# A change to a kernel

A Trainium2 kernel in raw Bass. Each change is traced through the code before it is run; then its result is given, and at the end why.

## The inputs

From the reference program:

~~~python
D_MODEL = 1024
BATCH = 1
SEQ = 256
DEPTH = 1
DEC_BATCH = 1
DEC_SEQ = 1024
PAST_LEN = 256
GRID_W = 64
D_ATT = 512
N_HEADS_ATT = 8
HEAD_DIM = 64
WIN_H = 8
WIN_W = 16
BAND_W = 2 * WIN_W
ATT_QBLOCK = 128
ATT_SCALE = HEAD_DIM ** -0.5
NEG_INF = -1e30
D_RG = 512
N_RG_BLOCKS = 8
RG_BLOCK = D_RG // N_RG_BLOCKS
CONV_W = 4
CONV_PAD_L = 2
CONV_PAD_R = 1
RG_C = 8.0
D_IN = 3 * D_ATT + 2 * D_RG
D_MIX = D_ATT + D_RG
N_KEYS = 128
N_EXPERTS = N_KEYS * N_KEYS
PEER_HEADS = 8
PEER_D_KEY = 256
PEER_D_HALF = PEER_D_KEY // 2
PEER_TOPK = 16
PEER_CHUNK = 128
RMS_EPS = 1e-6
kernel_name = "hybrid_natten_rglru_peer_diffusion_step"
_drawn_inputs = setup_inputs
def setup_inputs(seed: int = 0) -> dict:
    key = jax.random.key(seed)
    ks = jax.random.split(key, 26)
    nrm = lambda k, shape, s: jax.random.normal(k, shape, jnp.float32) * s
    lam_u = jax.random.uniform(ks[18], (DEPTH, 2, D_RG), jnp.float32, minval=0.9, maxval=0.999)
    return {
        "x_prompt": nrm(ks[0], (BATCH, SEQ, D_MODEL), 1.0),
        "x_sample": nrm(ks[1], (DEC_BATCH, DEC_SEQ, D_MODEL), 1.0),
        "c": nrm(ks[2], (DEC_BATCH, D_MODEL), 1.0),
        "cache_k": nrm(ks[3], (DEC_BATCH, DEPTH, PAST_LEN, N_HEADS_ATT, HEAD_DIM), 1.0),
        "cache_v": nrm(ks[4], (DEC_BATCH, DEPTH, PAST_LEN, N_HEADS_ATT, HEAD_DIM), 1.0),
        "state_rglru": nrm(ks[5], (DEC_BATCH, DEPTH, 2, D_RG), 0.5),
        "c_ctx": nrm(ks[6], (D_MODEL,), 1.0),
        "w_mod": nrm(ks[7], (DEPTH, D_MODEL, 6 * D_MODEL), 0.5 * D_MODEL ** -0.5),
        "b_mod": nrm(ks[8], (DEPTH, 6 * D_MODEL), 0.02),
        "norm_mix_w": 1.0 + nrm(ks[9], (DEPTH, D_MODEL), 0.02),
        "w_in": nrm(ks[10], (DEPTH, D_MODEL, D_IN), D_MODEL ** -0.5),
        "rpb": nrm(ks[11], (DEPTH, N_HEADS_ATT, 2 * WIN_H - 1, 2 * WIN_W - 1), 0.1),
        "conv_w": nrm(ks[12], (DEPTH, CONV_W, D_RG), CONV_W ** -0.5),
        "conv_b": nrm(ks[13], (DEPTH, D_RG), 0.02),
        "rg_w_a": nrm(ks[14], (DEPTH, 2, N_RG_BLOCKS, RG_BLOCK, RG_BLOCK), RG_BLOCK ** -0.5),
        "rg_b_a": nrm(ks[15], (DEPTH, 2, D_RG), 0.02),
        "rg_w_i": nrm(ks[16], (DEPTH, 2, N_RG_BLOCKS, RG_BLOCK, RG_BLOCK), RG_BLOCK ** -0.5),
        "rg_b_i": nrm(ks[17], (DEPTH, 2, D_RG), 0.02),
        "rg_lambda": jnp.log(lam_u) - jnp.log1p(-lam_u),
        "w_out": nrm(ks[19], (DEPTH, D_MIX, D_MODEL), D_MIX ** -0.5),
        "norm_ffn_w": 1.0 + nrm(ks[20], (DEPTH, D_MODEL), 0.02),
        "peer_w_q": nrm(ks[21], (DEPTH, D_MODEL, PEER_HEADS * PEER_D_KEY), D_MODEL ** -0.5),
        "peer_sub_keys": nrm(ks[22], (DEPTH, 2, N_KEYS, PEER_D_HALF), PEER_D_HALF ** -0.5),
        "peer_u": nrm(ks[23], (DEPTH, N_EXPERTS, D_MODEL), D_MODEL ** -0.5),
        "peer_v": nrm(ks[24], (DEPTH, N_EXPERTS, D_MODEL), 0.5),
        "norm_f_w": 1.0 + nrm(ks[25], (D_MODEL,), 0.02),
    }
def setup_inputs(seed=0):
    import zlib
    import numpy as np
    out = dict(_drawn_inputs(seed))
    spreads = {}
    factors = {'cache_k': 3.426,
     'cache_v': 2.861,
     'state_rglru': 6.07,
     'norm_mix_w': 2.859,
     'rpb': 8.0,
     'rg_b_a': 8.0,
     'rg_b_i': 6.837,
     'norm_ffn_w': 4.646,
     'norm_f_w': 2.803}
    for name, (base, spread) in spreads.items():
        noise = np.random.default_rng([zlib.crc32(name.encode()), seed]).standard_normal(out[name].shape)
        drawn = base * np.exp(spread * noise) if base else spread * noise
        out[name] = __import__('jax').numpy.asarray(drawn.astype(out[name].dtype))
    for name, factor in factors.items():
        out[name] = (out[name] * factor).astype(out[name].dtype)
    return out
~~~

## The kernel

This version passes the check below. Parts that the changes do not touch are left out, as marked.

~~~python
import itertools
from contextlib import ExitStack
from dataclasses import dataclass
import numpy as np
import concourse.bass as bass
from concourse import mybir
FP32 = mybir.dt.float32
FP32R = mybir.dt.float32r
BF16 = mybir.dt.bfloat16
U32 = mybir.dt.uint32
I32 = mybir.dt.int32
ALU = mybir.AluOpType
# ... lines 13 to 15 left out
D = 1024
KD = D // P
# ... lines 18 to 21 left out
DENSE_TILES = 4
GATHER_TILES = TILES - DENSE_TILES
CONTEXT_GATHER = 2
PLACE_DOTS = 32
# ... lines 26 to 34 left out
N_KEYS = 128
PEER_HEADS = 8
TOPK = 16
SLOTS = PEER_HEADS * TOPK
# ... lines 39 to 59 left out
        self.engine, self.semaphore, self.n = engine, semaphore, 0
# ... lines 61 to 82 left out
    def sem(self, name):
        semaphore = self.stack.enter_context(self.nc.semaphore(f"{self.stage}_{name}"))
        self.semaphores.append(semaphore)
        return semaphore
# ... lines 87 to 91 left out
        for semaphore in self.semaphores:
# ... lines 93 to 277 left out
        last = nc.tensor.matmul(row_ps[g * MOD_ROWS:(g + 1) * MOD_ROWS, :], keep["silu"][:, k, :], slab(k),
                                start=(k < 4), stop=(k >= 4), tile_position=(0, g * MOD_ROWS))
# ... lines 280 to 295 left out
KEY_RING = 4
# ... lines 297 to 300 left out
class Ahead:
    def __init__(self, keep, signals):
        self.row_in = [signals.sem(f"ahead_in{n}") for n in range(KEY_RING)]
        self.dots = signals.sem("ahead_dots")
# ... lines 305 to 309 left out
class Edge:
    def __init__(self, scope, signals):
        self.u_raw = scope.sb("u_raw", [P, 2, KD, P])
        self.u_id = scope.sb("u_id", [P, 2, KEYS_PER_ROUND], I32)
        self.dot = scope.sb("dot", [P, 2, KEYS_PER_ROUND])
        self.act_row = scope.sb("act_row", [P, SLOTS])
        self.h2_in = signals.sem("edge_h2_in")
        self.late_row = [self.u_raw[:, n, :, :].rearrange("p k n -> p (k n)") for n in range(LATE_RING - 4)]
        self.late_in = [signals.sem(f"edge_late_in{n}") for n in range(LATE_RING)]
# ... lines 319 to 324 stand in the diff
    if n >= KEY_RING:
        pool.wait_ge(ahead.dots, n - KEY_RING + 1)
    nc.gpsimd.indirect_dma_start(
        out=ahead.row[:, n % KEY_RING, :], out_offset=None, in_=io["u_rows"],
        in_offset=bass.IndirectOffsetOnAxis(ap=ahead.keep["expert_id"].cut(n, n + 1), axis=0))\
      .then_inc(ahead.row_in[n % KEY_RING], 16)
def key_dot(nc, ahead, dve, n):
    row = ahead.row[:, n % KEY_RING, :]
    dve.wait_ge(ahead.row_in[n % KEY_RING], 16 * (n // KEY_RING) + 16)
    nc.vector.tensor_tensor_reduce(out=row, in0=row, in1=ahead.x[:, n // SLOTS - ahead.first, :], scale=1.0, scalar=0.0,
                                   op0=ALU.mult, op1=ALU.add, accum_out=ahead.keep["dot"][:, n:n + 1])\
      .then_inc(ahead.dots, 1)
VALUE_GROUPS = 3
LATE_GROUPS = 14
class Values:
    GROUPS = P // 4
    def __init__(self, scope, signals, out, last_row):
# ... lines 342 to 348 left out
        self.row_in = [signals.sem(f"val_row_in{n}") for n in range(VALUE_GROUPS)]
        self.zeroed = signals.sem("val_zeroed")
        self.factor_ready = signals.sem("val_factor_ready")
        self.turned = signals.sem("val_turned")
        self.spread_ready = signals.sem("val_spread_ready")
        self.done = signals.sem("val_done")
        self.out_ready = signals.sem("val_out_ready")
        self.stored = signals.sem("val_stored")
# ... lines 357 to 365 left out
def factor_spread(nc, val, act, k, ps):
    act.wait_ge(val.turned, k + 1)
    act.wait_ge(val.zeroed, 1)
# ... lines 369 to 398 left out
def values_store(val, sp, k, target):
    sp.wait_ge(val.out_ready, k + 1)
    sp.dma_start(target.rearrange("p (k n) -> p k n", k=4), val.out).then_inc(val.stored, 16)
# ... lines 402 to 407 left out
class Early:
    def __init__(self, signals, name, k_ctx=None, first_bank=None):
# ... lines 410 to 412 left out
        self.slab_in = [[signals.sem(f"{name}_slab_in{b}{n}") for n in range(2)] for b in range(self.count)]
        self.k_in = signals.sem(f"{name}_k_in")
# ... lines 415 to 428 left out
def projection_and_rg_lru(nc, io, keep, g, hT, fused, v, early, ahead=None, units=(), spare=None, front=None):
    w_mod = io["w_mod"].rearrange("(j p) n -> p j n", p=P)
    context = g is CTX
    NT, TILES_G, CH = g.tokens, g.tiles, g.chunks
    C = len(CH)
# ... lines 434 to 438 left out
    RING = 2 * C
    with Scope(nc, f"proj_{g.name}") as s:
# ... lines 441 to 539 left out
        def _(pe):
# ... lines 541 to 588 left out
            for slot in range(SLOTS_PER_SLAB):
                gate_products(RG_TILES - 1, slot)
                for u in v_units(slot):
# ... lines 592 to 596 left out
                    else:
                        pe.wait_ge(v_taken, u - RING + 1)
# ... lines 599 to 683 left out
        def _(dve):
# ... lines 685 to 687 left out
            z, acc, z2, tmp = [work[:, n, :, :] for n in range(4)]
# ... lines 689 to 707 left out
            def dots(count):
# ... lines 709 to 735 left out
            def tile(ct, is_last):
# ... lines 737 to 759 left out
                if context:
                    edge = (NT - 1, 0)
# ... lines 762 to 783 left out
def attention(nc, io, keep, g, fused, v, catT, early, ahead=None, units=()):
# ... lines 785 to 798 left out
    with Scope(nc, f"att_{g.name}") as s:
# ... lines 800 to 816 left out
        v_in = s.sem("v_in")
        bias_in = [s.sem(f"bias_in{n}") for n in range(PAIRS)]
        bias_ready = s.sem("bias_ready")
        zeroed = s.sem("zeroed")
# ... lines 821 to 825 left out
        o_made = s.sem("o_made")
# ... lines 827 to 836 left out
        if not context:
            @block.sync
            def _(sp):
                for q in range(PAIRS):
# ... lines 841 to 843 left out
                    if q == 0:
                        sp.dma_start(v_ctx[:, :, :], io["v_ctx"].rearrange("l p n -> p l n")).then_inc(v_in, 16)
# ... lines 846 to 863 left out
        def _(pe):
# ... lines 865 to 889 left out
            def weigh(i):
                n, j = STEPS[i]
                _, key0, _, width, _ = QUERIES[n]
                pe.wait_ge(probT_ready, 2 * i + 2)
                if i:
                    pe.wait_ge(placed, i)
                chunks = parts(width)
                for c, (at, w) in enumerate(chunks):
                    for half in range(2):
                        cut = slice((2 * j + half) * HD, (2 * j + half + 1) * HD)
                        if at < width:
                            values = v[0:w, at // P + key0 // P, cut]
                        else:
                            values = v[:, at // P, cut] if context else v_ctx[:, (at - width) // P, cut]
                        last = nc.tensor.matmul(o_ps[64 * half:64 * half + 64, 0:P], values,
                                                probT[0:w, (2 * i + half) % TURNED, c, :],
                                                start=(c == 0), stop=(c == len(chunks) - 1))
                last.then_inc(o_made, 1)
# ... lines 908 to 921 left out
            for i in range(len(STEPS)):
# ... lines 923 to 928 left out
                if i == 1 and not context:
                    pe.wait_ge(v_in, 16)
# ... lines 931 to 935 left out
        def _(act):
# ... lines 937 to 943 left out
            def move(i, half):
                n, j = STEPS[i]
                h, width = 2 * i + half, QUERIES[n][3]
                keys = parts(width)
                act.wait_ge(prob_turned, h + 1)
                if i >= 2:
                    act.wait_ge(o_made, i - 1)
# ... lines 951 to 972 left out
        def _(dve):
            nc.vector.memset(zeros[:, :], 0.0).then_inc(zeroed, 1)
# ... lines 975 to 977 left out
            def dots(i):
                for _ in range(DOTS * (i + 1) // len(STEPS) - DOTS * i // len(STEPS)):
                    key_dot(nc, ahead, dve, dots_left.pop(0))
            def lowest(i):
# ... lines 982 to 985 left out
                if i == 0:
                    dve.wait_ge(zeroed, 1)
                for half in range(2):
# ... lines 989 to 992 left out
                    target = low_ctx if width else low
# ... lines 994 to 1024 left out
            def place(i):
                n, j = STEPS[i]
                at = g.at + QUERIES[n][0] * P
                dve.wait_ge(o_made, i + 1)
# ... lines 1029 to 1040 left out
def out_projection(nc, io, keep, g, catT, scratch, ahead=None, units=(), queries=None):
# ... lines 1042 to 1044 left out
    with Scope(nc, f"out_{g.name}") as s:
# ... lines 1046 to 1084 left out
        def _(sp):
# ... lines 1086 to 1095 left out
            sp.dma_start(scratch["gate"][:, cnd, :], gate[1][:, :]).then_inc(gate_out, 16)
            if queries:
                queries.load(io, sp)
            for i in range(PAIRS):
                for j in range(2):
                    sp.wait_ge(x1_ready, 2 * i + j + 1)
                    sp.dma_start(scratch["x1"][g.first + 2 * i + j], x1[:, j, :]).then_inc(x1_out[j], 16)
                if i + 1 < PAIRS:
                    load_x(i + 1)
                if not context and 2 * i + 2 == DENSE_TILES + 2:
                    sp.wait_ge(h2_ready, DENSE_TILES)
                    sp.dma_start(scratch["h2T"], catT[:, :, 0:DENSE_TILES * P]).then_inc(h2_out, 16)
# ... lines 1108 to 1152 left out
        def _(act):
# ... lines 1154 to 1174 left out
            if queries:
                made = keep["dot"][:, 0:CONTEXT_GATHER * SLOTS]
                act.wait_ge(ahead.dots, CONTEXT_GATHER * SLOTS)
                nc.scalar.activation(made, made, ACT.Gelu).then_inc(queries.gelu_ready, 1)
        @block.vector
        def _(dve):
            nc.vector.memset(eps[:, :], EPS).then_inc(eps_ready, 1)
            dots_left = list(units)
            def dots(count):
# ... lines 1184 to 1235 left out
class Queries:
    def __init__(self, scope, signals):
# ... lines 1238 to 1240 left out
        self.slab_in = [signals.sem(f"queries_slab_in{n}") for n in range(2)]
        self.keys_in = signals.sem("queries_keys_in")
        self.gelu_ready = signals.sem("queries_gelu_ready")
# ... lines 1244 to 1252 left out
        last = nc.tensor.matmul(q_ps[:, 0:width], slab[:, k, ct * P:(ct + 1) * P], h2T[:, k, at:at + width],
                                start=(k == 0), stop=(k == KD - 1))
# ... lines 1255 to 1257 left out
def routing(nc, io, keep, g, h2T, scratch, routes, ahead=None, val=None, early=None, queries=None, front=None):
# ... lines 1259 to 1261 left out
    C = len(CH)
# ... lines 1263 to 1274 left out
    with Scope(nc, f"route_{g.name}") as s:
# ... lines 1276 to 1325 left out
        def _(sp):
# ... lines 1327 to 1342 left out
            if not context:
                for i in range(NG):
                    sp.wait_ge(h2_ready, i + 1)
                    sp.dma_start(scratch["h2"][i], h2[:, i % 2, :]).then_inc(h2_out[i % 2], 16)
# ... lines 1347 to 1476 left out
        def _(dve):
# ... lines 1478 to 1589 left out
            if val:
                nc.vector.memset(val.spread[:, :], 0.0).then_inc(val.zeroed, 1)
# ... lines 1592 to 1632 left out
def place_weights(nc, io, keep, scratch, routes, ahead, edge):
    first, second, weight = routes
    UNITS = PEER_HEADS // 2 * LATENT_TILES
    BATCH, BATCHES = 4, 4
# ... lines 1637 to 1641 left out
    with Scope(nc, "place") as s:
# ... lines 1643 to 1652 left out
        out = edge.late_row[0]
# ... lines 1654 to 1668 left out
        factor_ready = s.sem("factor_ready")
        column_ready = s.sem("column_ready")
        values_done = s.sem("values_done")
        late_ready = s.sem("late_ready")
# ... lines 1673 to 1679 stand in the diff
        def tile_target(t):
            return scratch["g"].rearrange("r a t h e n -> a r t (h e n)")[:, :, t, :]
        def tile_grid(t):
            return grid[t % 2][:, :].rearrange("p (r x) -> p r x", x=2 * P)
        def half_target(h, lo, hi):
            return scratch["g"].rearrange("r a t h e n -> a r t h (e n)")[:, lo:hi, LAST_TILE, h, :]
        def half_grid(h, lo, hi):
            return grid[LAST_TILE % 2][:, :].rearrange("p (h r x) -> p h r x", h=2, x=P)[:, h, lo:hi, :]
        def tokens_in_grid(t, first):
# ... lines 1689 to 1693 left out
            return by_half[:, :, :, at:at + BATCH]
# ... lines 1695 to 1701 left out
        def _(pool):
            def gather_late(rows):
                for i in rows:
# ... lines 1705 to 1709 left out
                    nc.gpsimd.indirect_dma_start(
                        out=late_row[i % LATE_RING], out_offset=None, in_=io["v_rows"].rearrange("a b n -> (a b) n"),
                        in_offset=bass.IndirectOffsetOnAxis(ap=keep["value_id"].cut(at, at + 1), axis=0))\
                      .then_inc(edge.late_in[i % LATE_RING], 16)
# ... lines 1714 to 1725 left out
        def _(dve):
# ... lines 1727 to 1743 left out
            def body(t, m, before):
# ... lines 1745 to 1768 left out
                if before == 0:
                    dve.wait_ge(edge.x_in[0], 16)
# ... lines 1771 to 1774 left out
        def _(pe):
# ... lines 1776 to 1782 left out
            def late_products(g):
                pe.wait_ge(column_ready, g + 1)
                for i in range(4 * g, 4 * g + 4):
                    pe.wait_ge(edge.late_in[i % LATE_RING], 16 * (i // LATE_RING) + 16)
# ... lines 1787 to 1811 left out
        def _(act):
# ... lines 1813 to 1827 left out
            def late_values(before):
                if before % 2 == 0 and before // 2 + 1 < LATE_GROUPS:
                    factor_column(before // 2 + 1)
                if before == LATE_STEPS:
                    act.wait_ge(values_done, LATE_GROUPS)
                    nc.scalar.dma_start(keep["acc"][:, :, :].rearrange("p t n -> p (t n)").rearrange("p (k n) -> p k n", k=KD),
                                        scratch["h2T"]).then_inc(edge.h2_in, 16)
                    nc.scalar.activation(out, v_ps[:, :], ACT.Copy).then_inc(late_ready, 1)
                    act.wait_ge(late_ready, 1)
                    for t in range(4):
                        rows = slice(QUAD * t + GROUPS[0], QUAD * (t + 1))
                        nc.scalar.dma_start(scratch["ffn"][CTX.first + 1][rows, :], out[rows, :]).then_inc(late_stored, 16)
                if before == LATE_STEPS + 2:
                    act.wait_ge(late_stored, 64)
                    for n in range(2):
                        nc.scalar.dma_start(edge.u_raw[:, n, :, :], io["uT"][n]).then_inc(edge.u_in[n], 16)
# ... lines 1844 to 1863 left out
            def copy_batches(step, batches):
                t, m = step // STEPS, step % STEPS
                for b in batches:
                    act.wait_ge(made, BATCHES * step + b + 1)
                    nc.scalar.activation(tokens_in_grid(t, m * STEP + b * BATCH),
                                         ps[b][:, :].rearrange("p (t r e) -> p r e t", t=BATCH, e=2), ACT.Copy)\
# ... lines 1870 to 1882 left out
            nc.scalar.dma_start(half_target(1, FIRST_PAIRS, N_KEYS // 2), half_grid(1, FIRST_PAIRS, N_KEYS // 2))\
              .then_inc(edge.g_rest, 16)
        @block.sync
        def _(sp):
            sp.dma_start(ahead.x[:, 0, :], scratch["h2"][0]).then_inc(edge.x_in[0], 16)
            for t in range(LAST_TILE):
# ... lines 1889 to 1900 stand in the diff
    LATENT_GATHER = GATHER_TILES - CONTEXT_GATHER
    BATCH, RING = 8, KEY_RING
    GROUPS = P // 4
    FIRST, TURN = 8, SLOTS // BATCH
    WIDE = (SLOTS - PLACE_DOTS) // FIRST
    LAST = FIRST + (LATENT_GATHER - 1) * TURN
    with Scope(nc, "exp") as s:
# ... lines 1908 to 1910 left out
        with Scope(nc, "exp_whole") as first:
            v_whole = [first.sb(f"v{parity}", [P, PAIR, D]) for parity in range(2)]
            w_whole = [first.sb(f"w{parity}", [P, PAIR, TOK]) for parity in range(2)]
        v = [[s.sb(f"v_hi{parity}", [P, PAIR, D], FP32R)] for parity in range(2)]
        w = [[s.sb(f"w_hi{parity}", [P, PAIR, TOK], FP32R)] for parity in range(2)]
        g_raw = s.sb("g_raw", [P, 2 * DENSE_TILES, 2, P // 2])
        acc = keep["acc"]
        h2T = acc[:, :, :].rearrange("p t n -> p (t n)").rearrange("p (k n) -> p k n", k=KD)
        u_raw, u_id, dot, act_row = edge.u_raw, edge.u_id, edge.dot, edge.act_row
# ... lines 1920 to 1928 left out
        v_raw = s.sb("v_raw", [P, 2, D])
        for parity in range(2):
            v[parity].append(s.sb(f"v_lo{parity}", [P, PAIR, D], FP32R))
            w[parity].append(s.sb(f"w_lo{parity}", [P, PAIR, TOK], FP32R))
        a_ps = [s.psum(f"a_ps{n}", [P, SLAB]) for n in range(2)]
        o_ps = [s.psum(f"o_ps{n}", [P, 2, SLAB]) for n in range(2)]
        v_ps = s.psum("v_ps", [P, D])
        x_hi_ready = s.sem("x_hi_ready")
        xT_ready = s.sem("xT_ready")
        zeroed = s.sem("zeroed")
        pairs_ready = s.sem("pairs_ready")
        u_in = edge.u_in
        v_in = [s.sem(f"v_in{n}") for n in range(2)]
        g_in = s.sem("g_in")
        u_hi_ready = s.sem("u_hi_ready")
        u_ready = s.sem("u_ready")
        v_hi_ready = s.sem("v_hi_ready")
        v_ready = s.sem("v_ready")
        a_made = s.sem("a_made")
        hidden_ready = s.sem("hidden_ready")
        weighted = s.sem("weighted")
        w_hi_ready = s.sem("w_hi_ready")
        w_ready = s.sem("w_ready")
        o_made = s.sem("o_made")
        added = s.sem("added")
        x_in = edge.x_in
        key_in = [s.sem(f"key_in{n}") for n in range(RING)]
        wide_in = [s.sem(f"wide_in{n}") for n in range(WIDE)]
        value_in = [s.sem(f"value_in{n}") for n in range(2)]
        dots = s.sem("dots")
# ... lines 1959 to 1971 left out
        def walk(engine, body):
# ... lines 1973 to 1977 left out
            for k in range(LATENT_GATHER - 1):
                body(FIRST + TURN * k, 0, "both", k + 1, 0)
                body(FIRST + TURN * k + 1, 1, "both", None, 1)
                with engine.Fori(1, TURN // 2) as i:
                    body(FIRST + TURN * k + 2 * i, 0, "both", None, 2 * i)
                    body(FIRST + TURN * k + 2 * i + 1, 1, "both", None, 2 * i + 1)
            body(LAST, 0, "last", LATENT_GATHER, 0)
            body(LAST + 1, 1, "last", None, 1)
            with engine.Fori(1, FIRST // 2) as i:
# ... lines 1987 to 1989 left out
        def at_least(r, n):
            return not isinstance(r, int) or r >= n
        def key_units(r, mode):
            if mode == "keys":
                return [PLACE_DOTS + WIDE * r + j for j in range(WIDE)]
            if mode in ("both", "last"):
                return [BATCH * r + (SLOTS - BATCH * FIRST) + j for j in range(BATCH)]
# ... lines 1997 to 2008 stand in the diff
            if mode in ("both", "last"):
                return [2 * r - 2 * FIRST + i for i in range(2)]
            return []
        def value_turns(r, mode):
            if mode in ("both", "last"):
                return [r - FIRST, r - FIRST]
            return []
        @block.sync
        def _(sp):
            def load_u(n, e):
                if at_least(n, 2):
                    sp.wait_ge(u_ready, n - 1)
                sp.dma_start(u_raw[:, e, :, :], io["uT"][n]).then_inc(u_in[e], 16)
            def body(r, parity, mode, tile, _):
                if mode == "end":
                    sp.wait_ge(dots, SLOTS * LATENT_GATHER + HALF_SLOTS + RING)
                    load_early(io, keep, scratch, ahead, edge, sp)
# ... lines 2026 to 2047 stand in the diff
                if tile is not None and tile >= 2:
                    store(tile - 2)
                if mode == "both" and tile is not None and tile + 1 < LATENT_GATHER:
                    sp.wait_ge(dots, SLOTS * tile + RING)
                    sp.dma_start(xs[(tile + 1) % 2], scratch["h2"][tile + 1]).then_inc(x_in[(tile + 1) % 2], 16)
            def store(k):
                sp.wait_ge(out_ready, k + 2)
                sp.dma_start(scratch["ffn"][k + DENSE_TILES], out[:, :]).then_inc(out_stored, 16)
# ... lines 2056 to 2059 left out
        def _(pe):
            pe.sem_inc(a_made, 2)
            pe.sem_inc(values_done, 2)
            def body(r, parity, mode, tile, _):
# ... lines 2064 to 2078 left out
                if mode != "end":
                    for e in range(PAIR):
# ... lines 2081 to 2083 left out
                        for k in range(KD):
                            if isinstance(r, int) and n == 0:
                                pe.wait_ge(xT_ready, k + 1)
# ... lines 2087 to 2099 left out
                            turn.then_inc(factor_turned, 1)
                if at_least(r, 1):
                    g = r - 1
                    whole = mode == "keys" or isinstance(r, int) and r == FIRST
                    if whole:
                        pe.wait_ge(weighted, 2 * g + 2)
                        for e in range(PAIR):
                            pe.wait_ge(v_in[e], 16 * g + 16)
                    else:
                        pe.wait_ge(w_ready, 2 * g + 2 + 2)
                        pe.wait_ge(v_ready, 2 * g + 2)
                    for t in range(DENSE_TILES):
                        pe.wait_ge(added, DENSE_TILES * (g + 1) + t - 1)
                        for e in range(PAIR):
                            for part, xp in () if whole else ((0, 0), (0, 1), (1, 0)):
                                for c in range(2):
                                    mm = nc.tensor.matmul(
                                        o_ps[t % 2][:, c, :], w[1 - parity][part][:, e, t * P:(t + 1) * P],
                                        v[1 - parity][xp][:, e, c * SLAB:(c + 1) * SLAB],
                                        start=(e == 0 and part == 0 and xp == 0), stop=(e == 1 and part == 1))
                            for c in range(2) if whole else ():
                                mm = nc.tensor.matmul(
                                    o_ps[t % 2][:, c, :], w_whole[1 - parity][:, e, t * P:(t + 1) * P],
                                    v_whole[1 - parity][:, e, c * SLAB:(c + 1) * SLAB], start=(e == 0), stop=(e == 1))
                        mm.then_inc(o_made, 1)
# ... lines 2125 to 2128 left out
        def _(act):
# ... lines 2130 to 2132 left out
            act.sem_inc(v_hi_ready, PAIR * FIRST)
            act.sem_inc(w_hi_ready, PAIR * FIRST)
# ... lines 2135 to 2139 left out
            act.wait_ge(edge.h2_in, 16)
# ... lines 2141 to 2143 left out
            nc.scalar.activation(act_row[:, 0:PLACE_DOTS],
                                 keep["dot"][:, CONTEXT_GATHER * SLOTS:CONTEXT_GATHER * SLOTS + PLACE_DOTS], ACT.Gelu)
            def body(r, parity, mode, tile, local):
                if mode == "end":
                    return
                for e in range(PAIR):
                    n = 2 * r + e
                    if mode != "keys":
                        act.wait_ge(v_in[e], 16 * r + 16)
                        act.wait_ge(o_made, DENSE_TILES * (r - 1))
                        nc.scalar.activation(v[parity][0][:, e, :], v_raw[:, e, :], ACT.Copy).then_inc(v_hi_ready, 1)
                    if e == 0 and tile is not None and tile >= 2:
                        take_out(tile - 2)
                    act.wait_ge(a_made, n + 1 + 2)
                    if mode == "keys":
                        if at_least(r, 1):
                            act.wait_ge(weighted, n - 1)
                    else:
                        if isinstance(r, int) and r == FIRST:
                            act.wait_ge(weighted, n - 1)
# ... lines 2164 to 2166 left out
                    if mode != "keys":
                        act.wait_ge(weighted, n + 1)
                        nc.scalar.activation(w[parity][0][:, e, :], hidden[:, e, :], ACT.Copy).then_inc(w_hi_ready, 1)
                keys = key_units(r, mode) if mode != "last" else []
                if keys:
                    at = PLACE_DOTS + WIDE * r if mode == "keys" else BATCH * local
                    target = act_row[:, at:at + len(keys)] if isinstance(at, int) else act_row[:, bass.ds(at, len(keys))]
                    act.wait_ge(dots, keys[-1] + 1 + RING)
                    act.sem_inc(passed, 1)
                    nc.scalar.activation(target, dot[:, parity, 0:len(keys)], ACT.Gelu).then_inc(gelu_ready, 1)
# ... lines 2177 to 2182 left out
        def _(pool):
            def body(r, parity, mode, tile, _):
# ... lines 2185 to 2187 left out
                keys, groups = key_units(r, mode), value_groups(r, mode)
                if keys:
                    at = keys[0] - (SLOTS - HALF_SLOTS) if mode == "last" else keys[0]
                    c.step(nc.gpsimd.tensor_copy(u_id[:, parity, 0:len(keys)],
                                                 keep["expert_id"].latent_from(at, len(keys))))
                if groups:
                    c.step(nc.gpsimd.tensor_copy(
                        v_id[:, parity, 0:4 * len(groups)],
# ... lines 2196 to 2200 left out
                at_switch = mode == "both" and isinstance(r, int) and r == FIRST
                values = moves[4:] if at_switch else moves
                moves = moves[0:4] if at_switch else []
                for j, n in enumerate(keys):
                    moves.append(("key", j, n, 0))
                    if len(keys) == len(values) or j % 3 != 2:
                        moves += values[0:1]
                        del values[0:1]
                moves += values
# ... lines 2210 to 2216 stand in the diff
                            in_=io["u_rows"] if mode != "last" else io["v_rows"].rearrange("a b n -> (a b) n"),
                            in_offset=bass.IndirectOffsetOnAxis(ap=u_id[:, parity, j:j + 1], axis=0))\
                          .then_inc(landed, 16)
                    else:
                        if t == 0:
                            pool.wait_ge(values_done, n + 1)
                            if at_switch:
                                pool.wait_ge(dots, SLOTS - WIDE + 4 * j + 8 + RING)
                            pool.sem_inc(passed, 1)
                        nc.gpsimd.indirect_dma_start(
                            out=value_row[:, 4 * (j % 2) + t, :], out_offset=None,
                            in_=io["v_rows"].rearrange("a b n -> (a b) n"),
                            in_offset=bass.IndirectOffsetOnAxis(ap=v_id[:, parity, 4 * j + t:4 * j + t + 1], axis=0))\
# ... lines 2230 to 2233 left out
        def _(dve):
            dve.sem_inc(w_ready, 2 + PAIR * FIRST)
            dve.sem_inc(v_ready, PAIR * FIRST)
            dve.sem_inc(added, DENSE_TILES)
            dve.sem_inc(dots, RING + PLACE_DOTS)
# ... lines 2239 to 2244 left out
            for k in range(KD):
                dve.wait_ge(x_hi_ready, k + 1)
                nc.vector.tensor_tensor(xT[1][:, k, :], h2T[:, k, :], f32(xT[0][:, k, :]), ALU.subtract).then_inc(xT_ready, 1)
            split_u(1, 1)
            key_tile = [0]
            def body(r, parity, mode, tile, local):
# ... lines 2251 to 2253 left out
                keys = list(zip(range(WIDE), key_units(r, mode), key_turns(r, mode)))
# ... lines 2255 to 2257 left out
                wide = mode == "keys"
                def dot_product():
# ... lines 2260 to 2271 left out
                    nc.vector.tensor_tensor_reduce(out=row, in0=row, in1=x, scale=1.0, scalar=0.0, op0=ALU.mult, op1=ALU.add,
                                                   accum_out=dot[:, parity, j:j + 1]).then_inc(dots, 1)
                def late_value(j, n, turn):
# ... lines 2275 to 2278 left out
                    if j == 0 and tile is not None:
                        dve.wait_ge(factor_ready, tile)
                        nc.vector.tensor_scalar(late_sum, row, own_factor, None, ALU.mult).then_inc(dots, 1)
                    else:
                        dve.wait_ge(dots, n + RING)
                        nc.vector.scalar_tensor_tensor(late_sum, row, own_factor, late_sum, ALU.mult, ALU.add)\
                          .then_inc(dots, 1)
# ... lines 2286 to 2300 left out
                def spread():
# ... lines 2302 to 2309 left out
                    column = columns[:, q:q + 1] if isinstance(q, int) else columns[:, bass.ds(q, 1)]
                    four = factorT[:, 4 * q:4 * q + 4] if isinstance(q, int) else factorT[:, bass.ds(4 * q, 4)]
# ... lines 2312 to 2314 left out
                def weigh(e):
                    if not last:
                        n = 2 * r + e
                        dve.wait_ge(g_in, 16 * r + 16)
                        dve.wait_ge(hidden_ready, n + 1 + 2)
                        target = w_whole[parity][:, e, :] if wide else hidden[:, e, :]
                        nc.vector.tensor_tensor(target.rearrange("p (t n) -> p t n", n=P // 2),
# ... lines 2322 to 2333 stand in the diff
                        split_u(2 * r + 2 + e, e)
                def add_tile(back, t):
                    if at_least(r, back):
                        g = r - back
                        dve.wait_ge(o_made, DENSE_TILES * g + t + 1)
                        dve.wait_ge(added, DENSE_TILES * g + t + 1)
                        nc.vector.tensor_tensor(acc[:, t, :], o_ps[t % 2][:, :, :].rearrange("p c n -> p (c n)"),
                                                acc[:, t, :], ALU.add).then_inc(added, 1)
                if isinstance(r, int) and r == 1:
                    dve.wait_ge(zeroed, 1)
                    for half in range(2):
                        rows = slice(half * HALF_SLOTS, (half + 1) * HALF_SLOTS)
                        nc.vector.tensor_copy(pair_first[rows, :], keep["iota"][rows, half:2 * PAIR_GROUPS:2])\
                          .then_inc(pairs_ready, 1)
# ... lines 2348 to 2354 stand in the diff
                    spread()
# ... lines 2356 to 2374 stand in the diff
                if last:
                    k = LATENT_GATHER - 1
                    dve.wait_ge(values_done, GROUPS * k + PAIR_GROUPS + 2)
                    dve.wait_ge(dots, SLOTS * LATENT_GATHER + HALF_SLOTS + RING)
                    dve.wait_ge(out_stored, 16 * k + 16)
                    nc.vector.tensor_tensor(out[:, :], v_ps[:, :], late_sum, ALU.add).then_inc(out_ready, 1)
                    add_tile(1, DENSE_TILES - 2)
                    add_tile(1, DENSE_TILES - 1)
            walk(dve, body)
EARLY_TILES = 3
def load_early(io, keep, scratch, ahead, edge, sp):
    for t in range(EARLY_TILES):
        sp.dma_start(ahead.row[:, t, :], scratch["x1"][t]).then_inc(edge.early_in, 16)
    sp.dma_start(ahead.row[:, EARLY_TILES, :], scratch["gate"][:, LATENT_COND, :]).then_inc(edge.early_in, 16)
    sp.dma_start(keep["second_x"], io["norm_f"].partition_broadcast(P)).then_inc(edge.early_in, 16)
def final_norm(nc, io, keep, scratch, ahead, edge):
    RING = 4
    LATE = range(DENSE_TILES, TILES)
    BY_POOL = (4, 5, 6, 7)
    with Scope(nc, "last") as s:
# ... lines 2395 to 2406 left out
        y_out = [s.sem(f"y_out{n}") for n in range(RING)]
# ... lines 2408 to 2421 left out
        def _(sp):
            sp.dma_start(x1[:, EARLY_TILES, :], scratch["x1"][EARLY_TILES]).then_inc(x1_in, 16)
            for t in LATE:
                if t == LATENT_TILES:
                    sp.dma_start(gate[1], scratch["gate"][:, CONTEXT_COND, :]).then_inc(gate_in, 16)
                sp.dma_start(f[:, t, :], scratch["ffn"][t]).then_inc(late_in[t - DENSE_TILES], 16)
                sp.dma_start(x1[:, t, :], scratch["x1"][t]).then_inc(late_in[t - DENSE_TILES], 16)
            for t in range(TILES):
                sp.wait_ge(y_ready, t + 1)
                sp.dma_start(io["y"][t * P:(t + 1) * P, :], y[:, t % RING, :]).then_inc(y_out[t % RING], 16)
            for j in range(RING):
                sp.wait_ge(y_out[j], 16 * len(range(j, TILES, RING)))
        @block.gpsimd
        def _(pool):
            pool.wait_ge(edge.early_in, 16 * (EARLY_TILES + 2))
# ... lines 2437 to 2449 left out
        def _(dve):
            nc.vector.memset(eps[:, :], EPS).then_inc(eps_ready, 1)
            dve.wait_ge(edge.early_in, 16 * (EARLY_TILES + 2))
# ... lines 2453 to 2469 left out
            for t in range(TILES):
# ... lines 2471 to 2475 left out
                if t >= RING:
                    dve.wait_ge(y_out[t % RING], 16 * (t // RING))
                nc.vector.scalar_tensor_tensor(y[:, t % RING, :], dense(t), rstd[:, t:t + 1], norm_w, ALU.mult, ALU.mult)\
                  .then_inc(y_ready, 1)
ROOM = {"x1": (TILES, P, D), "h2T": (P, KD, DENSE_TILES * P), "g": (N_KEYS // 2, P, DENSE_TILES, 2, 2, P // 2),
        "h2": (GATHER_TILES - CONTEXT_GATHER, P, D), "gate": (P, 2, D), "ffn": (TILES, P, D)}
def program(nc, io):
    scratch = {name: nc.dram_tensor(f"scratch_{name}", shape, FP32).ap() for name, shape in ROOM.items()}
    with Scope(nc, "keep") as s:
# ... lines 2485 to 2498 left out
        keep["acc"] = s.sb("acc", [P, DENSE_TILES, D])
# ... lines 2500 to 2534 left out
        with Scope(nc, "edge") as e:
            edge = Edge(e, s)
# ... lines 2537 to 2545 left out
    arrays, io = laid_out(inputs), {}
    for name, a in arrays.items():
        io[name] = nc.dram_tensor(f"in_{name}", a.shape, mybir.dt.from_np(a.dtype), kind="ExternalInput").ap()
    for name, shape in OUTPUTS.items():
        io[name] = nc.dram_tensor(f"out_{name}", shape, FP32, kind="ExternalOutput").ap()
# ... lines 2551 to 2595 left out
~~~

## The check

Each version is built for the chip and then run in the instruction-level simulator with its race detector on. The run must end, and the outputs must be finite and agree with the reference within bounds. A version can fail by a data race, a semaphore race, a deadlock, NaN or inf, wrong values, a read of memory that it has not written, or a refusal by the build. The simulator fills memory that was never written with NaN and refuses most reads of bytes that still belong to an earlier tile.

## Change 1, to the kernel above

~~~diff
--- before.py
+++ after.py
@@ -319,6 +319,7 @@
         self.u_in = [signals.sem(f"edge_u_in{n}") for n in range(2)]
         self.x_in = [signals.sem(f"edge_x_in{n}") for n in range(2)]
         self.g_first = signals.sem("edge_g_first")
+        self.g_half = signals.sem("edge_g_half")
         self.g_rest = signals.sem("edge_g_rest")
         self.early_in = signals.sem("edge_early_in")
 def gather_keys(nc, io, ahead, pool, n):
@@ -1673,7 +1674,6 @@
         late_stored = s.sem("late_stored")
         placed = s.sem("placed")
         stored = [s.sem(f"stored{n}") for n in range(2)]
-        half_stored = s.sem("half_stored")
         block = s.block(clear=True)
         LAST_TILE = DENSE_TILES - 1
         HALF_TOKENS = P // 2
@@ -1889,12 +1889,11 @@
                 sp.wait_ge(placed, (t + 1) * PER_TILE)
                 sp.dma_start(tile_target(t), tile_grid(t)).then_inc(stored[t % 2], 16)
             sp.wait_ge(placed, LAST_TILE * PER_TILE + PER_TILE // 2)
-            sp.dma_start(half_target(0, 0, N_KEYS // 2), half_grid(0, 0, N_KEYS // 2)).then_inc(half_stored, 16)
+            sp.dma_start(half_target(0, 0, N_KEYS // 2), half_grid(0, 0, N_KEYS // 2)).then_inc(edge.g_half, 16)
             sp.wait_ge(placed, DENSE_TILES * PER_TILE)
             sp.dma_start(half_target(1, 0, FIRST_PAIRS), half_grid(1, 0, FIRST_PAIRS)).then_inc(edge.g_first, 16)
             sp.wait_ge(stored[0], 32)
             sp.wait_ge(stored[1], 16)
-            sp.wait_ge(half_stored, 16)
 def experts(nc, io, keep, scratch, ahead, edge):
     ROUNDS, PAIR = N_KEYS // 2, 2
     TOK = DENSE_TILES * P
@@ -1997,12 +1996,12 @@
             return []
         def key_turns(r, mode):
             if mode == "keys":
-                return [r - 1 for j in range(WIDE)] if at_least(r, 1) else [j // RING for j in range(WIDE)]
+                return [r for j in range(WIDE)]
             if mode in ("both", "last"):
-                return [BATCH // RING * r + WIDE // RING - BATCH // RING * FIRST + j // RING for j in range(BATCH)]
+                return [BATCH // RING * r - BATCH // RING * FIRST + j // RING for j in range(BATCH)]
             return []
         def key_slot(r, j, mode):
-            if mode == "keys" and at_least(r, 1):
+            if mode == "keys":
                 return (key_row[:, j, :] if j < RING else value_row[:, j - RING, :]), wide_in[j]
             return key_row[:, j % RING, :], key_in[j % RING]
         def value_groups(r, mode):
@@ -2026,22 +2025,31 @@
                     return
                 if tile == 0:
                     sp.dma_start(xs[1], scratch["h2"][1]).then_inc(x_in[1], 16)
-                for e in range(PAIR):
+                def load_g():
+                    if at_least(r, 1):
+                        sp.wait_ge(weighted, 2 * r)
+                    else:
+                        sp.wait_ge(edge.g_half, 16)
+                        sp.wait_ge(edge.g_first, 16)
+                    sp.dma_start(g_raw[:, :, :, :], scratch["g"][r].rearrange("a t h e n -> a (t h) e n")).then_inc(g_in, 16)
+                if mode == "keys":
+                    if at_least(r, 1):
+                        load_g()
+                    load_u(2 * r + 2, 0)
+                    load_u(2 * r + 3, 1)
+                    if not at_least(r, 1):
+                        load_g()
+                    if at_least(r, 2):
+                        sp.wait_ge(o_made, DENSE_TILES * (r - 1))
+                    for e in range(PAIR):
+                        n = 2 * r + e
+                        sp.dma_start(v_whole[parity][:, e, :], io["v_rows"][:, n, :]).then_inc(v_in[e], 16)
+                for e in range(PAIR if mode != "keys" else 0):
                     n = 2 * r + e
-                    if mode == "keys":
-                        if e == 0 and at_least(r, 2):
-                            sp.wait_ge(o_made, DENSE_TILES * (r - 1))
-                        target = v_whole[parity][:, e, :]
-                    else:
-                        sp.wait_ge(v_ready, n - 1)
-                        target = v_raw[:, e, :]
-                    sp.dma_start(target, io["v_rows"][:, n, :]).then_inc(v_in[e], 16)
+                    sp.wait_ge(v_ready, n - 1)
+                    sp.dma_start(v_raw[:, e, :], io["v_rows"][:, n, :]).then_inc(v_in[e], 16)
                     if e == 1:
-                        if at_least(r, 1):
-                            sp.wait_ge(weighted, 2 * r)
-                        else:
-                            sp.wait_ge(edge.g_first, 16)
-                        sp.dma_start(g_raw[:, :, :, :], scratch["g"][r].rearrange("a t h e n -> a (t h) e n")).then_inc(g_in, 16)
+                        load_g()
                     load_u(n + 2, e)
                 if isinstance(r, int) and r == 1:
                     sp.wait_ge(edge.g_rest, 16)
@@ -2210,7 +2218,9 @@
                 for what, j, n, t in moves:
                     if what == "key":
                         row, landed = key_slot(r, j, mode)
-                        pool.wait_ge(dots, n + 1 + RING - WIDE if mode == "keys" and at_least(r, 1) and (at_least(r, 2) or j >= RING) else n + 1)
+                        if mode == "keys" and not at_least(r, 1) and j == RING:
+                            pool.wait_ge(edge.g_half, 16)
+                        pool.wait_ge(dots, n + 1 + RING - WIDE if mode == "keys" and at_least(r, 1) else n + 1)
                         pool.sem_inc(passed, 1)
                         nc.gpsimd.indirect_dma_start(
                             out=row, out_offset=None,
@@ -2322,12 +2332,12 @@
                                                 hidden[:, e, :].rearrange("p (t n) -> p t n", n=P // 2), g_raw[:, :, e, :],
                                                 ALU.mult).then_inc(weighted, 1)
                 def split_w(e):
-                    if not last and not wide:
+                    if not last:
                         dve.wait_ge(w_hi_ready, 2 * r + e + 1)
                         nc.vector.tensor_tensor(w[parity][1][:, e, :], hidden[:, e, :], f32(w[parity][0][:, e, :]),
                                                 ALU.subtract).then_inc(w_ready, 1)
                 def split_v(e):
-                    if not last and not wide:
+                    if not last:
                         split(v[parity][1][:, e, :], v_raw[:, e, :], v[parity][0][:, e, :], v_hi_ready, v_ready, 2 * r + e)
                 def next_u(e):
                     if not last:
@@ -2348,7 +2358,18 @@
                 if mode == "last" and new_tile:
                     dve.wait_ge(pairs_ready, 2)
                 DOT = dot_product
-                add_tile(2, DENSE_TILES - 2)
+                if wide:
+                    add_tile(2, DENSE_TILES - 1)
+                    DOT(); DOT(); DOT(); DOT()
+                    weigh(0)
+                    if isinstance(r, int) and r == 0:
+                        dve.wait_ge(xT_ready, KD)
+                        nc.vector.memset(acc[:, :, :], 0.0).then_inc(zeroed, 1)
+                    DOT(); next_u(0); DOT(); DOT(); weigh(1); DOT(); next_u(1)
+                    add_tile(1, 0); DOT(); DOT(); add_tile(1, 1); DOT(); DOT(); add_tile(1, 2)
+                    return
+                if not (isinstance(r, int) and r == FIRST):
+                    add_tile(2, DENSE_TILES - 2)
                 factors(); DOT()
                 add_tile(2, DENSE_TILES - 1)
                 if not new_tile:
@@ -2356,19 +2377,12 @@
                 DOT(); split_v(0)
                 if not new_tile:
                     spread()
-                if wide:
-                    DOT(); DOT()
                 DOT(); weigh(0)
-                if isinstance(r, int) and r == 0:
-                    dve.wait_ge(xT_ready, KD)
-                    nc.vector.memset(acc[:, :, :], 0.0).then_inc(zeroed, 1)
                 if new_tile:
                     factors_turned()
                     spread(); spread()
                 DOT(); split_w(0); spread()
                 next_u(0)
-                if wide:
-                    DOT(); DOT()
                 DOT(); split_v(1); weigh(1); DOT(); split_w(1); spread()
                 next_u(1)
                 DOT(); add_tile(1, 0); DOT(); add_tile(1, 1)
~~~

### Trace

1. The hunks, in order.
- `Edge`: new semaphore `edge.g_half`, made through `signals`.
- `place_weights`: `half_stored` is removed; the half-0 store of `scratch["g"]` now increments `edge.g_half`; the closing `sp.wait_ge(half_stored, 16)` is dropped.
- `key_turns`: "keys" returns `r`; "both"/"last" lose `WIDE // RING`.
- `key_slot`: round 0 also uses `wide_in[j]` and, for j >= 4, `value_row`.
- SP body: `load_g()` waits on `g_half` and `g_first` at r=0; "keys" rounds are reordered (g, u, then `v_whole`).
- Pool: a wait on `g_half` at r=0, j=RING; the `dots` threshold is simplified.
- `split_w`, `split_v`: the `wide` guard goes.
- DVE body: a separate `wide` path; `add_tile(2, 2)` is skipped at r=FIRST; the `acc` memset moves into the wide path.

2. Constants. SLOTS=128, PLACE_DOTS=32, FIRST=8, so WIDE=96//8=12. RING=4, BATCH=8, DENSE_TILES=4. `dots` starts at 36, `added` at 4.

3. Key semaphore turns. The wait in `dot_product` is left out; `key_dot` has the form `16 * turn + 16`.
- `wide_in[j]` now gets 16 per round from r=0, so round r needs 16r+16, turn r. This matches.
- `key_in` gets nothing before r=8. At r=8 the turns are 16-16+j//4 = 0,0,0,0,1,1,1,1; at r=9 they are 2 and 3. Each slot receives two gathers per round, so the counts agree.

4. Pool `dots` waits. Key n is finished when `dots` = n+1+4.
- r=0: n=32+j, threshold 33+j. j=0..3 pass on the initial 36. j=4 waits for 37 (dot 32), j=11 for 44 (dot 39). DVE does those dots in order from earlier gathers, so no cycle forms.
- r=1: n=44+j, threshold n-7 = 37+j, the completion of key 32+j, which used the same slot j in round 0.
- r=7, j=11: n=127, threshold 120, key 115 = round 6, j=11.
- r=8: n=128+j, threshold 129+j, key 124+j. `key_row[j]` was last read by key 116+j, which is earlier. The `at_switch` waits are unchanged, and so is round 7's slot map.

5. Does the grid outlive its last reader? The half-0 store reads `grid[1]` (LAST_TILE=3), and `place` no longer waits for it. Round 0 now writes `value_row` at j=4..11; the allocation of `value_row` is left out. Pool waits on `edge.g_half` at j==RING, before its first `value_row` gather, which orders those gathers after the half-0 store.
Two other stores that `place` does not wait for read `grid[1]`: half 1 pairs 0..FIRST_PAIRS (`g_first`) and the rest (`g_rest`). In the old code the first `value_row` gather (r=1, j=4) waited for `dots` >= 41. That is key 36, the fifth DOT, where the old order had four DOTs before the fifth and `weigh(0)` after it: DOT, DOT, DOT DOT, DOT, weigh. So key 36 preceded `weigh(0)`, and the old gather was ordered after neither `g_first` nor `g_rest`. Those two stores therefore were not protecting `value_row`; only `half_stored` was, through the end of the block. The new Pool wait replaces exactly that.

6. Other early writers against the half-0 store.
- SP at r=0: the `xs[1]` load, then `load_u(2,0)`, `load_u(3,1)` into `edge.u_raw`, which lives in the edge scope, outside `place`. Then `load_g` waits on `g_half`, and only after it come `g_raw` and `v_whole[0]`. The wait is on the issuing sequencer, so these are ordered.
- ACT and DVE preambles write `xT` and the split u tiles with no wait on `g_half`. Their allocations are left out.
- Printed sizes: a grid is 64×256×4 = 64 KiB per partition, and half 0 of `grid[1]` is its first 32 KiB. In `exp`, `v_whole` takes 16 KiB and `w_whole` 8 KiB, then the scope closes. `v_hi` (16 KiB), `w_hi` (8 KiB) and `g_raw` (8×2×64×4 = 4 KiB) follow over the same base.
- `w_whole` is written in `weigh`, after `g_in`, hence after `g_half`.
Whether an unguarded buffer falls in those 32 KiB depends on lines left out; the printed lines show no such overlap.

7. `v_whole[0]` and `g_first`. The old code wrote it before waiting on `g_first`; the new code writes it after. In later rounds `sp.wait_ge(o_made, 4*(r-1))` covers PE's reads of group r-2, the previous user of that parity. `v_in[e]` still gains 16 per round, and PE waits for `16*g+16`. Are two loads in flight on one `v_in[e]` with no wait between them? The round-1 load follows `load_g` (`weighted` >= 2) and `load_u`, but `o_made` is only waited on from r=2. PE waits `v_in[e]` >= 16 for g=0, and the round-1 load brings it to 32. The old order had the same pair with still fewer waits before it. The Trainium skill page "DMA: Bandwidth & Descriptors" warns that two DMAs in flight on one semaphore can meet a count early. For r>=2 the wait on `o_made` 4(r-1) proves only load r-2 landed, so load r may fly beside load r-1. The old code used the same threshold at e==0, so the diff adds no new overlap, but the printed lines do not remove it; `weighted` >= 2r and `u_ready` only delay it. PE lines 2064 to 2078 are left out. This stays a possible semaphore race.

8. SP reorder, tested for a cycle. Round r>=1: `load_g` waits `weighted` >= 2r, from DVE round r-1. `load_u(2r+2)` waits `u_ready` >= 2r+1, the split of u number 2r, done by `next_u(0)` in round r-1; `load_u(2r+3)` needs `next_u(1)` of that round. At r=0 the thresholds 1 and 2 come from the preamble splits. DVE round r-1 ends in `add_tile(1, 0..2)`, needing `v_whole` of round r-2, issued earlier. `next_u` in round r needs these u loads and gets them before `v_whole` r. `g_rest` is still waited on at the end of r=1.

9. `added` sequence. The wide round r adds (r-2, t=3), then (r-1, t=0,1,2).
- r=1: g=0, t=0,1,2; `added` goes 4→7.
- r=2: g=0 t=3 →8; g=1 t=0..2 →11.
- r=7: g=5 t=3; g=6 t=0..2.
- r=8: t=2 is skipped, g=6 t=3 is added, then g=7 t=0,1.
- r=9: g=7 t=2,3.
Each tile is added once, in order. PE waits `added` >= 4(g+1)+t-1. For g=0, t=2 that is 5, tile 0 added, which frees `o_ps[0]`. For t=3 it is 6, freeing `o_ps[1]`. For g=1, t=0 it is 7, tile 2 added in round 1; t=1 needs 8, the first add of round 2, which needs `o_made` >= 4 only. PE makes the `a` products of round r before group r-1, so `weigh(1)` ahead of the adds is met.

10. DOT count in the wide path: 4+1+2+1+2+2 = 12 = WIDE. `factors()` and `spread()` are skipped; `value_groups` and `value_turns` are for "both"/"last" only. `w_ready` is pre-incremented by 2 + PAIR*FIRST and `v_ready` by PAIR*FIRST, and the `return` keeps the unguarded splits out of wide rounds.

11. The memset of `acc` still follows `weigh(0)` and `xT_ready` >= 8; `dve.wait_ge(zeroed, 1)` at r=1 precedes the first add. No new operand type or PSUM bank appears. Net one semaphore moves scope; `g_half` is incremented once and waited on at 16 by two engines.

12. Weighing. Turns, slot reuse, the `added` chain and the wait cycles close on printed lines, and no fault is certain. The riskiest new access is the round-0 gather into `value_row` while the half-0 store may be reading `grid[1]`, closed by `pool.wait_ge(edge.g_half, 16)` at j==RING. What remains possible is an overlap of that grid half with a preamble buffer, then the `v_in` overlap. The forecast is a pass.

Verdict before the run: it passes the check (chance of passing: 66 in 100).

### Result

The version failed with a semaphore race.

~~~text
SemaphoreRace: PE (I-15431) waits for semaphore $220 exp_v_in0 >= 16, which can be met by SP (I-14739) (incremented it to 16) and also by SP (I-14747) (incremented it to 32): on hardware the wait may pass after either.
~~~

## Trying a fix

Step 7 found this: PE's `exp_v_in0 >= 16` is its group-0 wait, and SP's increments to 16 and 32 are the `v_whole` loads of rounds 0 and 1. SP needs a landing wait between loads, including round 7 to round 8, where the preloaded `v_ready` gives no order.

~~~diff
--- before.py
+++ after.py
@@ -2044,8 +2044,12 @@
                     for e in range(PAIR):
                         n = 2 * r + e
+                        if at_least(r, 1):
+                            sp.wait_ge(v_in[e], 16 * r)
                         sp.dma_start(v_whole[parity][:, e, :], io["v_rows"][:, n, :]).then_inc(v_in[e], 16)
                 for e in range(PAIR if mode != "keys" else 0):
                     n = 2 * r + e
                     sp.wait_ge(v_ready, n - 1)
+                    if isinstance(r, int) and r == FIRST:
+                        sp.wait_ge(v_in[e], 16 * r)
                     sp.dma_start(v_raw[:, e, :], io["v_rows"][:, n, :]).then_inc(v_in[e], 16)
                     if e == 1:
~~~

Each increment of `v_in[e]` up to round 8 now comes after all increments that the previous group's wait counts, so PE's wait is met by one load. Later rounds are ordered by `v_ready`. The new waits name loads that SP has already issued, so they add no cycle; the counts stay 16 per round. What remains is a second fault in left-out allocations, such as a preamble buffer over `grid[1]` while the half-0 store reads it. Chance of passing: 77 in 100.

The patched version passed the check.

The run confirms that the message is gone and that no other fault shows in the simulator; it was not run on a chip. The patch cures the fault: the g and u loads stay first. It gives up having a round's load in flight beside the previous load of the same `e`, up to round 8. In the wide rounds, waiting for `o_made` >= 4r before the `v_whole` load would also order it. Neither added wait was tested alone.

## Why change 1 failed

The Trainium skill page "DMA: Bandwidth & Descriptors" gives the rule: each engine adds 1, so two DMAs in flight can fill one count together. Before the change the g load followed both v loads. PE first waits on `weighted` >= 2g+2, which follows `g_in`, and an increment lands after its engine's earlier writes. That the checker credits this cover is likely. A chip could read stale `v_whole` rows (not run).

The trace in hindsight. Step 7 named the pair and the rule, then discounted them: "The old order had the same pair with still fewer waits before it" and "the diff adds no new overlap". It compared only the waits SP makes before the second load. PE's preceding `pe.wait_ge(weighted, 2 * g + 2)` was never followed back through `dve.wait_ge(g_in, 16 * r + 16)` to the g load. Step 8 tested the reorder only for cycles. Step 12 then ranked the `v_in` overlap last, although no printed line closed it.

Step 5 also has a false step: it says the old `value_row` gather was ordered after neither `g_first` nor `g_rest`. In old round 1, Pool first waited at j=0..3 for `dots` >= n + 1, that is 45 to 48. A count of 48 is key 43, the twelfth DOT of round 0, which follows `weigh(0)` and so `g_in` and `g_first`. The old gather was therefore ordered after `g_first`, and the new `g_half` wait does not replace that; the patched version leaves this as it is and passed. Whether `value_row` lies over the bytes that the `g_first` store reads depends on allocations left out here.

The counts in steps 3, 4, 9 and 10 recount correctly. The other suspicion, a preamble buffer over half 0 of `grid[1]`, is untouched by the patch; the simulator passed the patched version without reporting it.

To carry over. When a change reorders DMAs on one queue and successive loads share a semaphore, follow each wait ahead of the consumer's wait back to the DMA behind it, and check whether that DMA is still issued after the load in question. If not, and the consumer's wait does not count the next load on that semaphore, that load needs a semaphore of its own or an order of its own: after the consumer's wait has passed, or after the earlier load's full count has landed.
